# A change to a kernel

A Trainium2 kernel in Tile. Each change is traced through the code before it is run; then its result is given, and at the end why.

## The inputs

From the reference program:

~~~python
D_MODEL = 1024
BATCH = 1
SEQ = 1024
DEPTH = 1
CTX_LEN = 256
GRID_W = 64
D_CONV = 1024
CONV_W = 3
N_Q_HEADS = 8
N_KV_HEADS = 2
HEAD_DIM = 128
GROUP = N_Q_HEADS // N_KV_HEADS
ROPE_THETA = 10000.0
D_FF = 2816
Q_BLOCK = 128
EPS = 1e-6
N_MOD = 9
Q_W = N_Q_HEADS * HEAD_DIM
KV_W = N_KV_HEADS * HEAD_DIM
PIECE_WIDTHS = (D_CONV, D_CONV, D_CONV, Q_W, KV_W, KV_W, 2 * D_MODEL)
D_IN = int(sum(PIECE_WIDTHS))
SPLITS = tuple(int(s) for s in np.cumsum(PIECE_WIDTHS)[:-1])
kernel_name = "hybrid_shortconv_gqa_macaron_dit_layer"
_drawn_inputs = setup_inputs
def setup_inputs(seed: int = 0) -> dict:
    key = jax.random.key(seed)
    ks = jax.random.split(key, 24)
    def nrm(k, shape, scale):
        return jax.random.normal(k, shape, jnp.float32) * scale
    def gain(k, shape):
        return 1.0 + 0.1 * jax.random.normal(k, shape, jnp.float32)
    L = DEPTH
    return {
        "x": nrm(ks[0], (BATCH, SEQ, D_MODEL), 1.0),
        "c": nrm(ks[1], (BATCH, D_MODEL), 1.0),
        "ctx": nrm(ks[2], (BATCH, CTX_LEN, D_MODEL), 1.0),
        "c_ctx": nrm(ks[3], (D_MODEL,), 1.0),
        "w_mod": nrm(ks[4], (L, D_MODEL, N_MOD * D_MODEL), 0.5 * D_MODEL ** -0.5),
        "b_mod": nrm(ks[5], (L, N_MOD * D_MODEL), 0.02),
        "norm1_g": gain(ks[6], (L, D_MODEL)),
        "norm2_g": gain(ks[7], (L, D_MODEL)),
        "norm3_g": gain(ks[8], (L, D_MODEL)),
        "ffn1_w_in": nrm(ks[9], (L, D_MODEL, 2 * D_FF), D_MODEL ** -0.5),
        "ffn1_w_out": nrm(ks[10], (L, D_FF, D_MODEL), D_FF ** -0.5),
        "w_in": nrm(ks[11], (L, D_MODEL, D_IN), D_MODEL ** -0.5),
        "conv_w": nrm(ks[12], (L, CONV_W, D_CONV), CONV_W ** -0.5),
        "q_norm_g": gain(ks[13], (L, HEAD_DIM)),
        "k_norm_g": gain(ks[14], (L, HEAD_DIM)),
        "w_branch_conv": nrm(ks[15], (L, D_CONV, D_MODEL), D_CONV ** -0.5),
        "w_branch_attn": nrm(ks[16], (L, Q_W, D_MODEL), Q_W ** -0.5),
        "w_out": nrm(ks[17], (L, D_MODEL, D_MODEL), D_MODEL ** -0.5),
        "ffn2_w_in": nrm(ks[18], (L, D_MODEL, 2 * D_FF), D_MODEL ** -0.5),
        "ffn2_w_out": nrm(ks[19], (L, D_FF, D_MODEL), D_FF ** -0.5),
        "final_g": gain(ks[20], (D_MODEL,)),
    }
def setup_inputs(seed=0):
    import zlib
    import numpy as np
    out = dict(_drawn_inputs(seed))
    spreads = {}
    factors = {'ctx': 8.0,
     'c_ctx': 5.192,
     'b_mod': 2.722,
     'norm1_g': 3.453,
     'norm3_g': 4.015,
     'q_norm_g': 8.0,
     'k_norm_g': 8.0}
    for name, (base, spread) in spreads.items():
        noise = np.random.default_rng([zlib.crc32(name.encode()), seed]).standard_normal(out[name].shape)
        drawn = base * np.exp(spread * noise) if base else spread * noise
        out[name] = __import__('jax').numpy.asarray(drawn.astype(out[name].dtype))
    for name, factor in factors.items():
        out[name] = (out[name] * factor).astype(out[name].dtype)
    return out
~~~

## The kernel

This version passes the check below. Parts that the changes do not touch are left out, as marked.

~~~python
import math
from contextlib import ExitStack
import concourse.bass as bass
import concourse.tile as tile
from concourse import mybir
from concourse._compat import with_exitstack
from concourse.masks import make_identity
F32 = mybir.dt.float32
F32R = mybir.dt.float32r
I32 = mybir.dt.int32
AF = mybir.ActivationFunctionType
ALU = mybir.AluOpType
AX = mybir.AxisListType
PSUM = bass.MemoryType.PSUM
DRAM = bass.MemoryType.DRAM
P = 128
D = 1024
KD = D // P
L = 1024
CT = 256
FF = 2816
NH = FF // P
HD = 128
# ... lines 24 to 28 left out
O_BG, O_CG, O_VC, O_Q, O_K, O_V, O_GC, O_GA = 0, 1024, 2048, 3072, 4096, 4352, 4608, 5632
C0, C1, CC = ("l", 0, 512), ("l", 512, 512), ("c", 0, CT)
A_BUFS = 38
W_BUFS = 4
AHEAD = 2
SLOT = 1024
# ... lines 35 to 61 left out
):
    nc = tc.nc
    act, dve, pool, pe, sp = nc.scalar, nc.vector, nc.gpsimd, nc.tensor, nc.sync
    const = ctx.enter_context(tc.tile_pool(name="const", bufs=1))
    apool = ctx.enter_context(tc.tile_pool(name="apool", bufs=A_BUFS))
    wpool = ctx.enter_context(tc.tile_pool(name="wpool", bufs=5))
# ... lines 68 to 70 left out
    dram = ctx.enter_context(tc.tile_pool(name="dram", bufs=1, space=DRAM))
    n_tiles = [0]
    def uniq(s):
        n_tiles[0] += 1
        return f"{s}_{n_tiles[0]}"
    def atile(name, shape=(P, SLOT), dt=F32):
        return apool.tile(list(shape), dt, tag="A", name=uniq(name))
    def ttile(name, n=512, dt=F32):
        t = tpool.tile([P, 512], dt, tag="t", name=uniq(name))
        return t[:, :n]
    def small(name, n, dt=F32):
        return spool.tile([P, n], dt, tag=f"s{n}_{name}", name=uniq(name))
    def ps_s(n=512):
        return psum.tile([P, 512], F32, tag="s", name=uniq("ps"), bufs=5)[:, :n]
    def ps_t(n=512):
        return psum.tile([P, 512], F32, tag="t", name=uniq("pt"), bufs=2)[:, :n]
    def ps_o(n=512):
        return psum.tile([P, 512], F32, tag="o", name=uniq("po"), bufs=1)[:, :n]
    strict = [False]
    def matmul(out, w, x, start, stop, pinned=False):
        inst = pe.matmul(out, w, x, start=start, stop=stop)
        if pinned or strict[0]:
            tc.keep_in_program_order(inst)
    def load(out, in_):
        inst = sp.dma_start(out=out, in_=in_)
        if strict[0]:
            tc.keep_in_program_order(inst)
# ... lines 98 to 107 left out
    act.copy(out=ones_r[:], in_=ones[:])
# ... lines 109 to 111 left out
    def load_vectors(group, rows):
        raw = ttile("vraw", P)
# ... lines 114 to 121 left out
        dst = bcol[:] if group == "b" else cols[:, n_vec[0] : n_vec[0] + r0]
# ... lines 123 to 130 left out
    modl = const.tile([P, 72], F32, name="modl")
    modc = const.tile([P, 40], F32, name="modc")
    def split(src, hi, lo, lo_eng=None, hi_eng=None):
        if hi_eng is dve:
            dve.tensor_copy(out=hi, in_=src)
        else:
            act.copy(out=hi, in_=src)
        (lo_eng or dve).tensor_sub(out=lo, in0=src, in1=hi.bitcast(F32))
    def load_w(src, shape, lo_eng=None):
        raw = wpool.tile([P, SLOT], F32, tag="raw", name=uniq("raw"), bufs=3)
# ... lines 141 to 169 stand in the diff
        dve.tensor_scalar(
            out=y[:].bitcast(I32), in0=a.bitcast(I32), scalar1=-0.5, scalar2=1597463007.0,
            op0=ALU.mult, op1=ALU.add,
        )
        for _ in range(3):
            dve.scalar_tensor_tensor(out=t[:], in0=y[:], scalar=-0.5, in1=y[:], op0=ALU.mult, op1=ALU.mult)
            dve.tensor_mul(out=t[:], in0=t[:], in1=a)
            dve.scalar_tensor_tensor(out=y[:], in0=t[:], scalar=1.5, in1=y[:], op0=ALU.add, op1=ALU.mult)
        return y
    def rstd_cols(accs, n, dim):
        nt = n // P
        pss = ps_t(nt)
        for j in range(nt):
            for i, acc in enumerate(accs):
                matmul(
                    pss[:, j : j + 1], acc[:, j * P : (j + 1) * P], ones[:], start=(i == 0),
                    stop=(i == len(accs) - 1), pinned=True,
                )
        a = small("rs_a", nt)
        dve.tensor_scalar(out=a[:], in0=pss, scalar1=dim * EPS, scalar2=None, op0=ALU.add)
        return rsqrt_cols(a[:], nt)
    def bcast(y, n):
        pr = ps_t(n)
# ... lines 193 to 217 stand in the diff
                        )
                yield
            parts = []
            for acc in accs:
# ... lines 222 to 228 stand in the diff
                matmul(pm[:1], ones_r[:], ah, start=True, stop=False, pinned=True)
                matmul(pm[:1], ones_r[:], al, start=False, stop=True, pinned=True)
                row = ttile("mrow")
                act.copy(out=row[:1], in_=pm[:1])
                mcol = small("mcol", 4)
                for j in range(4):
                    sp.dma_start(out=mcol[:, j : j + 1], in_=row[:1, j * P : (j + 1) * P])
                c0 = m * 8 + half * 4
                dve.tensor_add(out=mod[:, c0 : c0 + 4], in0=mcol[:], in1=bcol[:, c0 : c0 + 4])
            yield
    def fetch_mod(m, half):
        raws = []
        for kk in range(KD // 2):
            raw = atile("rawm", (P, 2, 512))
            o = m * D + half * 512
            load(out=raw[:], in_=w_mod[0, kk * 256 : (kk + 1) * 256, o : o + 512].rearrange("(a p) n -> p a n", p=P))
            raws.append(raw)
        return raws
    def first_mod(m, half, raws):
        sc = silu_c[:].rearrange("p (v k) -> p k v", k=KD)
        pr = ps_s()
# ... lines 250 to 252 left out
        act.copy(out=row[:2], in_=pr[:2])
# ... lines 254 to 258 left out
        for v, mod in enumerate((modl, modc)):
            dve.tensor_add(out=mod[:, c0 : c0 + 4], in0=pv2[:, v], in1=bcol[:, c0 : c0 + 4])
    def norm_gain(name, m, gname):
        g = {}
        for s, mod in (("l", modl), ("c", modc)):
            if s == "c" and m >= 5:
                continue
            t = const.tile([P, 8], F32, name=f"{name}_{s}")
            dve.tensor_scalar(
                out=t[:], in0=mod[:, (m + 1) * 8 : (m + 2) * 8], scalar1=1.0, scalar2=math.sqrt(D),
                op0=ALU.add, op1=ALU.mult,
            )
            o = voff[gname]
            dve.tensor_mul(out=t[:], in0=t[:], in1=cols[:, o : o + 8])
            g[s] = t
        return g
    def half_gate(name, m):
        g = {}
        for s, mod in (("l", modl), ("c", modc)):
            if s == "c" and m >= 5:
                continue
            t = const.tile([P, 8], F32, name=f"{name}_{s}")
# ... lines 281 to 295 stand in the diff
        for k in range(KD):
            sq = (acc, acc2)[k] if k < 2 else ttile("sq", n)
            act.activation(out=sq, in_=xs(k, ch), func=AF.Square)
            if k >= 2:
                a, eng = ((acc, dve), (acc2, pool))[k % 2]
                eng.tensor_add(out=a, in0=a, in1=sq)
        dve.tensor_add(out=acc, in0=acc, in1=acc2)
        return acc
    def modulated_norm(xs, hh, hl, ch, gain, mod, m):
        s, o, n = ch
        acc = sum_squares(xs, ch)
        yield
        y = rstd_cols([acc], n, D)
        yield
        pr = bcast(y, n)
        for k in range(KD):
            if k == KD // 2:
                yield
            t = ttile("nt", n)
            dve.tensor_mul(out=t, in0=xs(k, ch), in1=pr)
            dve.tensor_scalar(
                out=t, in0=t, scalar1=gain[s][:, k : k + 1], scalar2=mod[s][:, m * 8 + k : m * 8 + k + 1],
                op0=ALU.mult, op1=ALU.add,
            )
            split(t, hh(k, ch), hl(k, ch), dve if k % 3 == 0 else pool)
        yield
    mods = {"l": modl, "c": modc}
    def run(steps, n=None):
        if n is None:
            for _ in steps:
                pass
# ... lines 327 to 406 stand in the diff
            self.r[i][k] = t
        def modulated(self, out, k, ch, pr):
            dve.tensor_mul(out=out, in0=self.xs(k, ch), in1=pr)
            act.activation(
# ... lines 411 to 433 stand in the diff
            sq = self.acc[0] if d == 0 else ttile("sq")
            act.activation(out=sq, in_=self.xs(d, C1), func=AF.Square)
            if d == KD - 1:
                self.acc.append(sq)
            elif d:
                dve.tensor_add(out=self.acc[0], in0=self.acc[0], in1=sq)
        def norm1(self):
            y = rstd_cols(self.acc, 512, D)
            yield
            pr = bcast(y, 512)
            yield
            for k in range(4):
                f = self.h0[k]
                t22 = ttile("h22")
                if self.plain:
                    self.r[0][k] = atile("h12", (P, 2, 512))
                    t12 = self.r[0][k][:, 0]
                else:
                    t12 = ttile("h12")
                self.modulated(t12, k, C1, pr)
                self.modulated(t22, k + 4, C1, pr)
                self.keep(3, k, t22)
                t1, t2 = ttile("nt"), ttile("nt")
                t3 = ttile("nt")
                pool.tensor_sub(out=t1, in0=t12, in1=f[:, 0])
                dve.tensor_sub(out=t3, in0=t22, in1=t12)
                self.keep(7, k, t3)
                dve.tensor_sub(out=t2, in0=t22, in1=t1)
                self.keep(5, k, t1, pool)
                self.keep(6, k, t2)
                dve.tensor_sub(out=t2, in0=t2, in1=f[:, 1])
                self.keep(4, k, t2, pool)
                yield
        def part_second(self, k):
            t = self.r[0][k]
            h = atile("r0", (P, 2, 512), F32R)
            split(t[:, 0], h[:, 0], h[:, 1])
            self.r[0][k] = h
# ... lines 472 to 519 stand in the diff
            act.copy(out=u, in_=self.product(1))
# ... lines 521 to 528 stand in the diff
                run(norm, 1)
# ... lines 530 to 541 stand in the diff
            p5 = self.product(5)
            dve.tensor_add(out=v, in0=v, in1=p5)
            dve.tensor_add(out=u, in0=u, in1=p5)
            dve.tensor_add(out=u, in0=u, in1=self.product(3))
            return u, v
        def ffn(self, w_o, gate, last_chunks, after):
            def hidden(a, b, j, ch):
                if j % 2 == 0:
                    t = atile("hid", (P, 2, 512), F32R)
                    g = t[:, 0], t[:, 1]
                else:
                    g = ttile("gh", dt=F32R), ttile("gl", dt=F32R)
                act.activation(out=a, in_=a, func=AF.Silu)
                dve.tensor_mul(out=a, in0=a, in1=b)
# ... lines 556 to 562 stand in the diff
                for j in js:
                    u, c = self.next_first()
# ... lines 565 to 577 stand in the diff
                    s, o, n = ch
                    full = (C0, C1)[o // 512]
                    a = o - full[1]
                    for dt in range(KD):
                        po = ps_s(n)
                        c = (dt % 4) * P
                        terms = []
                        for j in (2 * pr, 2 * pr + 1):
                            wt = ws[j, dt // 4]
                            gh, gl = hid[j, full]
                            terms.append((wt[:, 0, c : c + P], wt[:, 1, c : c + P], gh[:, a : a + n], gl[:, a : a + n]))
                        mm3(po, terms)
                        dve.scalar_tensor_tensor(
                            out=xs(dt, ch), in0=po, scalar=gate[:, dt : dt + 1], in1=xs(dt, ch),
                            op0=ALU.mult, op1=ALU.add,
# ... lines 593 to 599 stand in the diff
        toks = []
        for j in range(n // P):
            t = atile("xtok")
            load(out=t[:], in_=src[o + j * P : o + (j + 1) * P, :])
# ... lines 604 to 615 stand in the diff
    load_vectors("b", [("b", b_mod[0])])
    first_mod(1, 0, fetch_mod(1, 0))
# ... lines 618 to 653 stand in the diff
            run(norm1, 1)
        elif t == 3:
            run(turnc)
            load_vectors(1, [
                ("g2", norm2_g[0]), ("g3", norm3_g[0]), ("gf", final_g), ("qg", q_norm_g[0]),
# ... lines 659 to 713 stand in the diff
        a1, b1 = mix.third(u, v)
        return (C0, a0, b0), (C1, a1, b1)
    def gate(dst, j, ch, g):
        act.activation(out=g, in_=g, func=AF.Sigmoid)
        sp.dma_start(out=dst[j, :, ch[1] : ch[1] + 512], in_=g)
    for i in range(KD):
        u = atile("u")
        for ch, cg, vc in mixed():
            dve.tensor_mul(out=u[:, ch[1] : ch[1] + 512], in0=cg, in1=vc)
        run(normc2, 1)
        for ch, bg, gc in mixed():
# ... lines 725 to 728 left out
            for j in (0, 2):
                a, b = max(o, 1 - j), min(o + 512, L + 1 - j)
                ya = y[:, a - o : b - o]
                dve.scalar_tensor_tensor(
                    out=ya, in0=u[:, a + j - 1 : b + j - 1], scalar=col(f"w{j}", i), in1=ya, op0=ALU.mult, op1=ALU.add
                )
            dve.tensor_mul(out=y, in0=y, in1=bg)
            sp.dma_start(out=yd[i, :, o : o + 512], in_=y)
        if i % 2:
            for ch, g0, g1 in mixed():
                gate(gad, i - 1, ch, g0)
                gate(gad, i, ch, g1)
# ... lines 741 to 749 stand in the diff
            for h in range(2)
        ]
    def proj_256(ps, w, ch, o):
        mm3(ps, [
            (h_hi(k, ch)[:, o : o + P], h_lo(k, ch)[:, o : o + P], w[k // 4][0][:, k % 4], w[k // 4][1][:, k % 4])
# ... lines 755 to 757 left out
    v_hi = [atile("vh", (P, 4, 256), F32R) for _ in range(2)]
# ... lines 759 to 765 left out
        ch = CC if kt < 2 else C0 if kt < 6 else C1
# ... lines 767 to 772 left out
        sp.dma_start(out=rope_t[i][:], in_=rope[i])
# ... lines 774 to 778 left out
    def heads2(w, ch, g, dst):
# ... lines 780 to 782 left out
        for b in range(nt // 2):
            ps = ps_s()
# ... lines 785 to 820 left out
        for h in range(2):
            pt = ps_t(n)
            for j in range(nt):
                src = xt[j // 2][:, (j % 2) * 256 + h * HD : (j % 2) * 256 + (h + 1) * HD]
# ... lines 825 to 833 left out
        for ch in (C0, C1):
# ... lines 835 to 845 left out
    before = iter(())
# ... lines 847 to 850 left out
        before = h
# ... lines 852 to 854 left out
    for ch in (C0, C1):
# ... lines 856 to 862 left out
        for ch in (C0, C1):
# ... lines 864 to 878 left out
    class Unit:
        def __init__(self, hd, ch):
            self.hd, self.ch, self.g = hd, ch, hd // (NQ // NKV)
        def begin(self):
            o = self.ch[1]
            self.qs = wpool.tile([P, 2, 512], F32R, tag="wl", name=uniq("qs"), bufs=W_BUFS)
            split(q_f[self.hd][:, o : o + 512], self.qs[:, 0], self.qs[:, 1])
            self.pc = atile("pc", (P, 4, CT))
            self.pl = []
            self.rsum = small("rsum", 4)
        def scores(self, qt):
# ... lines 890 to 894 left out
            parts = [(self.pc[:, qt], sx)]
# ... lines 896 to 899 left out
                pl = wpool.tile([P, SLOT], F32, tag="raw", name=uniq("pl"), bufs=3)
# ... lines 901 to 903 left out
            for j in range(2):
                ps = ps_s()
# ... lines 906 to 913 left out
        def turn(self, kt):
            pt = ps_t()
            for qt in range(4):
                src = self.pc[:, qt, kt * P : (kt + 1) * P] if kt < 2 else self.pl[qt][:, (kt - 2) * P : (kt - 1) * P]
                transpose(pt[:, qt * P : (qt + 1) * P], src)
            pts = wpool.tile([P, 2, 512], F32R, tag="wh", name=uniq("pts"), bufs=W_BUFS)
            split(pt, pts[:, 0], pts[:, 1])
            return pts
        def values(self, kt, pts):
            if kt == 0:
                self.po = ps_o()
            po = self.po
# ... lines 926 to 929 left out
        def output(self):
# ... lines 931 to 934 left out
            pr = ps_t()
# ... lines 936 to 941 left out
        def second(self):
            turned = {}
            for kt in range(10 + AHEAD):
                if kt < 10:
                    turned[kt] = self.turn(kt)
                if kt >= AHEAD:
                    self.values(kt - AHEAD, turned.pop(kt - AHEAD))
                yield
            self.output()
# ... lines 951 to 953 left out
    def merge(j, ch):
# ... lines 955 to 958 left out
        sp.dma_start(out=ga, in_=gad[j, :, o : o + 512])
        sp.dma_start(out=z, in_=zd[j, :, o : o + 512])
        ps = ps_s()
# ... lines 962 to 973 left out
    for u in units[1:]:
        before = units[units.index(u) - 1].second()
        u.begin()
        for qt in range(4):
            u.scores(qt)
            run(before, 3)
        run(before)
    before = units[-1].second()
    run(before, 4)
    merge(0, C0)
    run(before, 4)
    merge(1, C0)
    run(before)
    for j in range(KD):
# ... lines 988 to 1006 stand in the diff
            ])
            dve.scalar_tensor_tensor(
                out=xs(d, ch), in0=ps, scalar=modl[:, 40 + d : 41 + d], in1=xs(d, ch), op0=ALU.mult, op1=ALU.add
            )
            if ch == C1:
                fast.square(d)
                if d in (0, 1):
                    run(first, 1)
# ... lines 1015 to 1020 left out
    def final(ch):
        s, o, n = ch
        acc = sum_squares(xs, ch)
# ... lines 1024 to 1030 left out
        for j in range(n // P):
            ot = atile("ot")
            for half in range(2):
                pt = ps_s()
# ... lines 1035 to 1042 left out
    last_chunks = (C0, ("l", 512, 256), ("l", 768, 256))
# ... lines 1044 to 1070 left out
def kernel(**inputs):
# ... lines 1072 to 1078 left out
    for name in _INS:
        a = _np.ascontiguousarray(inputs[name])
        arrays[f"in_{name}_dram"] = a
        args.append(nc.dram_tensor(f"in_{name}_dram", a.shape, _mybir.dt.from_np(a.dtype), kind="ExternalInput").ap())
    a = _rope_tables()
    arrays["in_rope_dram"] = a
    args.append(nc.dram_tensor("in_rope_dram", a.shape, _mybir.dt.from_np(a.dtype), kind="ExternalInput").ap())
    for i, (shape, dtype) in enumerate(_OUTS):
        dt = _mybir.dt.from_np(_np.dtype(dtype))
        args.append(nc.dram_tensor(f"out_{i}_dram", shape, dt, kind="ExternalOutput").ap())
# ... lines 1089 to 1093 left out
~~~

## The check

Each version is built for the chip and then run in the instruction-level simulator with its race detector on. The run must end, and the outputs must be finite and agree with the reference within bounds. A version can fail by a data race, a semaphore race, a deadlock, NaN or inf, wrong values, a read of memory that it has not written, or a refusal by the build. The simulator fills memory that was never written with NaN and refuses most reads of bytes that still belong to an earlier tile. Tile gives a tile its slot at its first write; tiles of one tag take their slots in the order in which the code first writes them, while other ready work may be reordered; a deadlock over slots is found when the kernel is built.

## Change 1, to the kernel above

~~~diff
--- before.py
+++ after.py
@@ -141,29 +141,19 @@
         hi = wpool.tile([P, SLOT], F32R, tag="wh", name=uniq("wh"), bufs=W_BUFS)
         lo = wpool.tile([P, SLOT], F32R, tag="wl", name=uniq("wl"), bufs=W_BUFS)
         a, b = shape
-        load(out=raw[:].rearrange("p (a b) -> p a b", a=a), in_=src)
-        split(raw[:], hi[:], lo[:], lo_eng)
-        v = lambda t: t[:].rearrange("p (a b) -> p a b", a=a)
+        n = a * b
+        v = lambda t: t[:, :n].rearrange("p (a b) -> p a b", a=a)
+        load(out=v(raw), in_=src)
+        split(raw[:, :n], hi[:, :n], lo[:, :n], lo_eng)
         return v(hi), v(lo)
     def load_cols(w, o, lo_eng=None):
         return load_w(w[:, o : o + P].rearrange("(k p) n -> p k n", p=P), (KD, P), lo_eng)
-    def load_rows(w, r, lo_eng=None):
-        return load_w(w[r : r + P, :].rearrange("p (k n) -> p k n", n=P), (KD, P), lo_eng)
     def mm3(ps, terms, k0=0, k1=None):
         last = len(terms) - 1
         for i, (wh, wl, xh, xl) in list(enumerate(terms))[k0:k1]:
             matmul(ps, wh, xh, start=(i == 0), stop=False)
             matmul(ps, wh, xl, start=False, stop=False)
             matmul(ps, wl, xh, start=False, stop=(i == last))
-    def mm3_together(groups, tick):
-        half = len(groups[0][1]) // 2
-        for k in range(half):
-            for ps, terms in groups:
-                mm3(ps, terms, k, k + 1)
-            tick()
-        for ps, terms in groups:
-            mm3(ps, terms, half)
-            tick()
     def rsqrt_cols(a, n):
         y = small("rs_y", n)
         t = small("rs_t", n)
@@ -193,25 +183,18 @@
         for j in range(n // P):
             transpose(pr[:, j * P : (j + 1) * P], y[:, j : j + 1].to_broadcast([P, P]), pinned=True)
         return pr
-    def later_mod(m, raws=None):
+    def later_mod(m):
         nv = 2 if m < 5 else 1
         for half in range(2):
             accs = [ttile(f"macc{v}") for v in range(nv)]
             o = m * D + half * 512
             for k in range(KD):
-                if raws is not None:
-                    raw = raws[half][k // 2][:, k % 2]
-                else:
-                    raw = ttile("rawm")
-                    load(out=raw, in_=w_mod[0, k * P : (k + 1) * P, o : o + 512])
+                raw = ttile("rawm")
+                load(out=raw, in_=w_mod[0, k * P : (k + 1) * P, o : o + 512])
                 for v in range(nv):
                     s = silu_c[:, v * 8 + k : v * 8 + k + 1]
                     if k == 0:
                         dve.tensor_scalar(out=accs[v], in0=raw, scalar1=s, scalar2=None, op0=ALU.mult)
-                    elif m == 2 and v == 1:
-                        t = ttile("mprod")
-                        act.activation(out=t, in_=raw, func=AF.Copy, scale=s)
-                        pool.tensor_add(out=accs[v], in0=accs[v], in1=t)
                     else:
                         dve.scalar_tensor_tensor(
                             out=accs[v], in0=raw, scalar=s, in1=accs[v], op0=ALU.mult, op1=ALU.add
@@ -222,7 +205,7 @@
                 ah, al = ttile("acch", dt=F32R), ttile("accl", dt=F32R)
                 split(acc, ah, al)
                 parts.append((ah, al))
-            for _ in range(3 if m == 2 else 6):
+            for _ in range(6):
                 yield
             for (ah, al), mod in zip(parts, (modl, modc)):
                 pm = ps_t()
@@ -281,15 +264,22 @@
             dve.tensor_scalar(out=t[:], in0=mod[:, m * 8 : (m + 1) * 8], scalar1=0.5, scalar2=None, op0=ALU.mult)
             g[s] = t
         return g
-    class Stream:
-        def __init__(self, name, dt, n_lat=KD, ctx_too=True):
-            self.lat = [atile(f"{name}l{k}", dt=dt) for k in range(n_lat)]
-            self.ctx = [atile(f"{name}c{k}", dt=dt) for k in range(2)] if ctx_too else None
+    class Latents:
+        def __init__(self, name):
+            self.name, self.t = name, {}
+        def pair(self, k, i):
+            if (k, i) not in self.t:
+                self.t[k, i] = atile(self.name, (P, 2, 512))
+            return self.t[k, i]
         def __call__(self, k, ch):
             s, o, n = ch
-            if s == "l":
-                return self.lat[k][:, o : o + n]
-            return self.ctx[k // 4][:, (k % 4) * CT : (k % 4 + 1) * CT]
+            a = o % 512
+            return self.pair(k % 4, o // 512)[:, k // 4, a : a + n]
+    class Context:
+        def __init__(self, name, dt=F32):
+            self.t = [atile(name, (P, 4, CT), dt) for _ in range(2)]
+        def __call__(self, k, ch=CC):
+            return self.t[k // 4][:, k % 4]
     def sum_squares(xs, ch):
         n = ch[2]
         acc, acc2 = ttile("sq_acc", n), ttile("sq_acc2", n)
@@ -327,80 +317,22 @@
         else:
             for _ in range(n):
                 next(steps, None)
-    def ffn(xs, hh, hl, w_i, w_o, gate, chunks, tick, last_chunks=None, after=lambda ch, d: None, ws0=None):
-        for pr in range(NH // 2):
-            js = (2 * pr, 2 * pr + 1)
-            hid, ws, slots = {}, {}, {}
-            def terms(j, i, ch):
-                wh, wl = ws[j][i]
-                return [(wh[:, k], wl[:, k], hh(k, ch), hl(k, ch)) for k in range(KD)]
-            def hidden(j, ch, pa, pb):
-                n = ch[2]
-                if n == CT:
-                    if "c" not in slots:
-                        slots["c"] = atile("hidc", (P, 4, CT), F32R)
-                    g = slots["c"][:, 2 * (j % 2) : 2 * (j % 2) + 2]
-                else:
-                    g = atile("hid", (P, 2, 512), F32R)[:]
-                hid[j, ch] = g
-                sa = ttile("sa", n)
-                act.activation(out=sa, in_=pa, func=AF.Silu)
-                dve.tensor_mul(out=sa, in0=sa, in1=pb)
-                split(sa, g[:, 0], g[:, 1])
-            def products(j, ch):
-                pa, pb = ps_s(ch[2]), ps_s(ch[2])
-                mm3(pa, terms(j, 0, ch))
-                tick(pr)
-                mm3(pb, terms(j, 1, ch))
-                hidden(j, ch, pa, pb)
-                tick(pr)
-            def weights(j):
-                ws[j] = load_cols(w_i, j * P), load_cols(w_i, FF + j * P)
-            if pr == 0:
-                ws.update(ws0 or {})
-                for j in js:
-                    if j not in ws:
-                        weights(j)
-                for ch in chunks:
-                    if ch == C0:
-                        pab = [ps_s() for _ in range(4)]
-                        mm3_together([(pab[i], terms(js[i // 2], i % 2, ch)) for i in range(4)], lambda: tick(0))
-                        for i, j in enumerate(js):
-                            hidden(j, ch, pab[2 * i], pab[2 * i + 1])
-                    else:
-                        for j in js:
-                            products(j, ch)
-            else:
-                for j in js:
-                    weights(j)
-                    for ch in chunks:
-                        products(j, ch)
-            wo = [load_rows(w_o, j * P) for j in js]
-            for ch in chunks if pr < NH // 2 - 1 or last_chunks is None else last_chunks:
-                s, o, n = ch
-                full = ch if s == "c" else (C0, C1)[o // 512]
-                a = o - full[1]
-                for d in range(KD):
-                    po = ps_s(n)
-                    mm3(po, [
-                        (
-                            wo[i][0][:, d], wo[i][1][:, d],
-                            hid[j, full][:, 0, a : a + n], hid[j, full][:, 1, a : a + n],
-                        )
-                        for i, j in enumerate(js)
-                    ])
-                    dve.scalar_tensor_tensor(
-                        out=xs(d, ch), in0=po, scalar=gate[s][:, d : d + 1], in1=xs(d, ch),
-                        op0=ALU.mult, op1=ALU.add,
-                    )
-                    if pr == NH // 2 - 1:
-                        after(ch, d)
+    def out_pieces(w, js):
+        ws = {}
+        for j in js:
+            t = wpool.tile([P, SLOT], F32, tag="raw", name=uniq("raw"), bufs=3)
+            load(t[:], w[j * P : (j + 1) * P, :])
+            for half in range(2):
+                wt = wpool.tile([P, 2, 512], F32R, tag="wh", name=uniq("wo"), bufs=W_BUFS)
+                split(t[:, half * 512 : (half + 1) * 512], wt[:, 0], wt[:, 1])
+                ws[j, half] = wt
+        return ws
     class Winograd:
-        FIRST = 3
-        def __init__(self, xs, gain, mod, m, pairs, plain=False):
+        def __init__(self, xs, gain, mod, m, pairs, plain=False, ahead=3, with_side=False):
             self.xs, self.gain, self.mod, self.m, self.plain = xs, gain, mod, m, plain
             self.r = {i: [None] * 4 for i in range(8)}
-            self.source, self.ahead = self.lefts(pairs), []
+            self.n_ahead, self.side, self.started, self.n_left = ahead, None, [], 0
+            self.source, self.ready = self.lefts(pairs, with_side), []
         def keep(self, i, k, src, lo_eng=None):
             t = atile(f"r{i}", (P, 2, 512), F32R)
             split(src, t[:, 0], t[:, 1], lo_eng)
@@ -411,23 +343,19 @@
                 out=out, in_=out, func=AF.Identity, scale=self.gain[:, k : k + 1],
                 bias=self.mod[:, self.m * 8 + k : self.m * 8 + k + 1],
             )
-        def norm0(self):
+        def norm0(self, in_place=False):
             acc = sum_squares(self.xs, C0)
             yield
             y = rstd_cols([acc], 512, D)
             yield
             pr = bcast(y, 512)
-            self.h0 = []
-            for k in range(4):
-                f = atile("h0", (P, 2, 512))
-                self.h0.append(f)
-                for i in range(2):
-                    self.modulated(f[:, i], k + 4 * i, C0, pr)
-                self.keep(1, k, f[:, 0])
-                self.keep(2, k, f[:, 1], pool)
-                if k == 1:
-                    yield
-            yield
+            self.h0 = [self.xs.pair(k, 0) if in_place else atile("h0", (P, 2, 512)) for k in range(4)]
+            for i in range(2):
+                for k in range(4):
+                    h = self.h0[k][:, i]
+                    self.modulated(h, k + 4 * i, C0, pr)
+                    self.keep(1 + i, k, h, pool if i else None)
+                yield
         def square(self, d):
             if d == 0:
                 self.acc = [ttile("sq_acc")]
@@ -472,48 +400,61 @@
         def parts(self, k, ch):
             t = self.r[(1, 2, 0, 3)[2 * (ch == C1) + k // 4]][k % 4]
             return t[:, 0], t[:, 1]
-        def lefts(self, pairs):
+        def lefts(self, pairs, with_side):
             def cols(src):
                 t = wpool.tile([P, SLOT], F32, tag="raw", name=uniq("raw"), bufs=3)
                 load(t[:].rearrange("p (k n) -> p k n", n=P), src.rearrange("(k p) n -> p k n", p=P))
                 return t[:, :512], t[:, 512:]
             def parts(src):
-                t = wpool.tile([P, 2, 512], F32R, tag="wl", name=uniq("wl"), bufs=W_BUFS)
+                tag = "wh" if 4 <= self.n_left < 2 * self.n_ahead - 2 else "wl"
+                self.n_left += 1
+                t = wpool.tile([P, 2, 512], F32R, tag=tag, name=uniq(tag), bufs=W_BUFS)
                 split(src, t[:, 0], t[:, 1])
                 return t
-            def rest(a, b):
+            def rest(a, b, side):
                 s1, s2, s3 = ttile("s1"), ttile("s2"), ttile("s3")
                 pool.tensor_add(out=s1, in0=b[0], in1=b[1])
                 pool.tensor_sub(out=s2, in0=s1, in1=a[0])
                 yield parts(s2)
                 pool.tensor_sub(out=s3, in0=a[0], in1=b[0])
                 yield parts(s3)
+                if side:
+                    yield parts(b[0])
                 yield parts(b[1])
                 yield parts(s1)
                 pool.tensor_sub(out=s2, in0=a[1], in1=s2)
                 yield parts(s2)
-            for a, _ in pairs[: self.FIRST]:
+            n = self.n_ahead
+            for a, _ in pairs[:n]:
                 yield from map(parts, cols(a))
             for j, (wa, wb) in enumerate(pairs):
                 a, b = cols(wa), cols(wb)
-                if j >= self.FIRST:
+                if j >= n:
                     yield from map(parts, a)
-                yield from rest(a, b)
+                yield from rest(a, b, with_side and j >= n)
+                if with_side and j < n:
+                    yield from map(parts, a + b)
         def prefetch(self, n):
-            while len(self.ahead) < n:
+            while len(self.ready) < n:
                 w = next(self.source, None)
                 if w is None:
                     break
-                self.ahead.append(w)
+                self.ready.append(w)
+        def left(self):
+            self.prefetch(4)
+            return self.ready.pop(0)
+        def terms(self, ps, w, i, k):
+            r = self.r[i][k]
+            wh, wl = (w[:, v, k * P : (k + 1) * P] for v in range(2))
+            matmul(ps, wh, r[:, 0], start=k == 0, stop=False)
+            matmul(ps, wh, r[:, 1], start=False, stop=False)
+            matmul(ps, wl, r[:, 0], start=False, stop=k == 3)
         def product(self, i):
-            self.prefetch(4)
-            w, ps = self.ahead.pop(0), ps_s()
+            w, ps = self.left(), ps_s()
             for k in range(4):
-                r = self.r[i][k]
-                wh, wl = (w[:, v, k * P : (k + 1) * P] for v in range(2))
-                matmul(ps, wh, r[:, 0], start=k == 0, stop=False)
-                matmul(ps, wh, r[:, 1], start=False, stop=False)
-                matmul(ps, wl, r[:, 0], start=False, stop=k == 3)
+                self.terms(ps, w, i, k)
+            if self.side:
+                self.side(i, w)
             return ps
         def first(self):
             u, c = ttile("u"), ttile("c")
@@ -521,8 +462,7 @@
             dve.tensor_add(out=c, in0=u, in1=self.product(2))
             return u, c
         def start(self, norm):
-            self.started = []
-            for _ in range(self.FIRST):
+            for _ in range(self.n_ahead):
                 t = wpool.tile([P, 2, 512], F32, tag="wh", name=uniq("uc"), bufs=W_BUFS)
                 u, c = t[:, 0], t[:, 1]
                 act.copy(out=u, in_=self.product(1))
@@ -530,12 +470,31 @@
                 dve.tensor_add(out=c, in0=u, in1=self.product(2))
                 self.started.append((u, c))
             run(norm)
+        def start_together(self, tick):
+            n = self.n_ahead
+            self.prefetch(2 * n)
+            ws = [self.ready.pop(0) for _ in range(2 * n)]
+            ps, uc = [ps_s() for _ in range(n)], [atile("uc", (P, 2, 512)) for _ in range(n)]
+            for k in range(4):
+                for j in range(n):
+                    self.terms(ps[j], ws[2 * j], 1, k)
+                tick()
+            for j in range(n):
+                act.copy(out=uc[j][:, 0], in_=ps[j])
+                p2 = ps_s()
+                for k in range(4):
+                    self.terms(p2, ws[2 * j + 1], 2, k)
+                dve.tensor_add(out=uc[j][:, 1], in0=uc[j][:, 0], in1=p2)
+                self.started.append((uc[j][:, 0], uc[j][:, 1]))
+                tick()
         def next_first(self):
             return self.started.pop(0) if self.started else self.first()
         def second(self, u):
             v, b = ttile("v"), ttile("b")
             dve.tensor_add(out=u, in0=u, in1=self.product(6))
             dve.tensor_add(out=v, in0=u, in1=self.product(7))
+            if self.side:
+                self.side(0, self.left())
             dve.tensor_sub(out=b, in0=v, in1=self.product(4))
             return v, b
         def third(self, u, v):
@@ -556,7 +515,7 @@
                 split(a, *g)
                 hid[j, ch] = g
             for pr in range(NH // 2):
-                hid, ws = {}, {}
+                hid = {}
                 js = (2 * pr, 2 * pr + 1)
                 if pr == 0:
                     self.start(self.norm1())
@@ -565,13 +524,7 @@
                     v, b = self.second(u)
                     hidden(c, b, j, C0)
                     hidden(*self.third(u, v), j, C1)
-                for j in (2 * pr, 2 * pr + 1):
-                    t = wpool.tile([P, SLOT], F32, tag="raw", name=uniq("raw"), bufs=3)
-                    load(t[:], w_o[j * P : (j + 1) * P, :])
-                    for half in range(2):
-                        wt = wpool.tile([P, 2, 512], F32R, tag="wh", name=uniq("wo"), bufs=W_BUFS)
-                        split(t[:, half * 512 : (half + 1) * 512], wt[:, 0], wt[:, 1])
-                        ws[j, half] = wt
+                ws = out_pieces(w_o, js)
                 if pr < NH // 2 - 1:
                     self.prefetch(3)
                 for ch in (C0, C1) if pr < NH // 2 - 1 else last_chunks:
@@ -593,7 +546,7 @@
                         )
                         if pr == NH // 2 - 1:
                             after(ch, dt)
-    xs = Stream("x", F32)
+    xs, xc = Latents("x"), Context("xc")
     def fetch_tokens(ch):
         s, o, n = ch
         src = x[0] if s == "l" else ctxt[0]
@@ -604,12 +557,12 @@
             toks.append(t)
         return toks
     def turn_tokens(ch, toks, on_act=False):
-        n = ch[2]
+        s, o, n = ch
         for k in range(KD):
             pt = (ps_o if k % 2 else ps_t)(n)
             for j, t in enumerate(toks):
                 transpose(pt[:, j * P : (j + 1) * P], t[:, k * P : (k + 1) * P])
-            (act.copy if on_act or k % 2 else dve.tensor_copy)(out=xs(k, ch), in_=pt)
+            (act.copy if on_act or k % 2 else dve.tensor_copy)(out=(xc if s == "c" else xs)(k, ch), in_=pt)
             if k % 2:
                 yield
     strict[0] = True
@@ -618,36 +571,48 @@
     t0 = fetch_tokens(C0)
     raws = fetch_mod(1, 1)
     run(turn_tokens(C0, t0))
-    h_hi, h_lo = Stream("h1h", F32R), Stream("h1l", F32R)
+    def column_pairs(w, offsets):
+        return [tuple(w[:, o : o + P] for o in ab) for ab in offsets]
+    ffn_offsets = [(j * P, FF + j * P) for j in range(NH)]
+    half1 = Winograd(xs, None, modl, 0, column_pairs(ffn1_w_in[0], ffn_offsets), ahead=4, with_side=True)
     gain1 = {}
-    norm0, norm1, normc = (modulated_norm(xs, h_hi, h_lo, ch, gain1, mods, 0) for ch in (C0, C1, CC))
+    norm0, norm1 = half1.norm0(), half1.norm1()
     run(norm0, 1)
     first_mod(1, 1, raws)
     gain1.update(norm_gain("gain1", 0, "g1"))
-    w0 = {0: (load_cols(ffn1_w_in[0], 0), load_cols(ffn1_w_in[0], FF))}
+    half1.gain = gain1["l"]
+    half1.prefetch(4)
     run(norm0, 1)
     first_mod(0, 0, fetch_mod(0, 0))
     t1 = fetch_tokens(C1)
-    w0[1] = load_cols(ffn1_w_in[0], P, pool), load_cols(ffn1_w_in[0], FF + P, pool)
+    half1.prefetch(8)
     raws = fetch_mod(0, 1)
     tx = fetch_tokens(CC)
-    raws2 = []
     run(norm0, 1)
     run(turn_tokens(C1, t1, True))
     turnc = turn_tokens(CC, tx)
-    gate1 = {}
+    hc_hi, hc_lo = [], []
+    normc = modulated_norm(xc, lambda k, ch: hc_hi[0](k), lambda k, ch: hc_lo[0](k), CC, gain1, mods, 0)
+    xd = dram.tile([KD, P, L], F32, name="xd")
+    cxd = dram.tile([2, P, 4 * CT], F32, name="cxd")
+    hd = dram.tile([NH, P, L], F32, name="hd")
+    zd = dram.tile([KD, P, L], F32, name="zd")
+    yd = dram.tile([KD, P, L], F32, name="yd")
+    gcd = dram.tile([KD, P, L], F32, name="gcd")
+    gad = dram.tile([KD, P, L], F32, name="gad")
     def all_later_mods():
-        yield from later_mod(2, raws2)
-        gate1.update(half_gate("gate1", 2))
-        for m in range(3, 9):
+        for m in range(2, 9):
             yield from later_mod(m)
-    steps, ticks = all_later_mods(), [0]
-    def tick1(pr):
+    def put(ch):
+        for k in range(KD):
+            sp.dma_start(out=xd[k, :, ch[1] : ch[1] + 512], in_=xs(k, ch))
+    ticks, steps = [0], all_later_mods()
+    def tick1():
         ticks[0] += 1
         t = ticks[0]
         if t == 1:
-            raws2.append(fetch_mod(2, 0))
-            run(norm1, 1)
+            for d in range(KD):
+                half1.square(d)
         elif t == 2:
             first_mod(0, 1, raws)
             run(norm0)
@@ -659,55 +624,148 @@
                 ("kg", k_norm_g[0]), ("w0", conv_w[0, 0]), ("w1", conv_w[0, 1]), ("w2", conv_w[0, 2]),
             ])
         elif t == 4:
+            run(norm1, 1)
+        elif t == 5:
+            put(C0)
             run(norm1)
-            raws2.append(fetch_mod(2, 1))
-        elif t == 6:
-            run(normc, 1)
-        elif t == 9:
-            run(normc, 1)
-        elif t == 10:
+            put(C1)
+            for i in range(2):
+                sp.dma_start(out=cxd[i], in_=xc.t[i][:].rearrange("p a b -> p (a b)"))
+    half1.start_together(tick1)
+    strict[0] = False
+    run(normc, 2)
+    c_acc = []
+    hid_c = {}
+    def side(j):
+        pc = ps_o()
+        def do(i, w):
+            if i not in (0, 1, 2, 4):
+                return
+            dst, k0 = pc[:, :CT] if i in (1, 2) else pc[:, CT:], 4 * (i in (2, 4))
+            for k in range(4):
+                wh, wl = (w[:, v, k * P : (k + 1) * P] for v in range(2))
+                xh, xl = hc_hi[0](k0 + k), hc_lo[0](k0 + k)
+                matmul(dst, wh, xh, start=k0 + k == 0, stop=False)
+                matmul(dst, wh, xl, start=False, stop=False)
+                matmul(dst, wl, xh, start=False, stop=k0 + k == 7)
+            if i == 4:
+                if j % 2 == 0:
+                    hid_c[j // 2] = atile("hidc", (P, 4, CT), F32R)
+                g = hid_c[j // 2]
+                sa = ttile("sa", CT)
+                act.activation(out=sa, in_=pc[:, :CT], func=AF.Silu)
+                dve.tensor_mul(out=sa, in0=sa, in1=pc[:, CT:])
+                split(sa, g[:, 2 * (j % 2)], g[:, 2 * (j % 2) + 1])
+        return do
+    def spill(a, b, j, ch):
+        act.activation(out=a, in_=a, func=AF.Silu)
+        dve.tensor_mul(out=a, in0=a, in1=b)
+        sp.dma_start(out=hd[j, :, ch[1] : ch[1] + 512], in_=a)
+    for j in range(NH):
+        late = bool(half1.started)
+        half1.side = None if late else side(j)
+        u, c = half1.next_first()
+        v, b = half1.second(u)
+        spill(c, b, j, C0)
+        spill(*half1.third(u, v), j, C1)
+        if j == 0:
+            hc_hi.append(Context("h1ch", F32R))
+            hc_lo.append(Context("h1cl", F32R))
             run(normc)
-        if t >= 5:
-            run(steps, 1 + t % 2 if pr else 2 if t < 11 else 4 if t < 14 else 1)
-        if t == 10:
-            strict[0] = False
-    gain2 = {}
+        if late:
+            do = side(j)
+            for i in (1, 2, 0, 4):
+                do(i, half1.left())
+        if j >= 2:
+            run(steps, 9)
+        if j % 2:
+            ws = out_pieces(ffn1_w_out[0], (j - 1, j))
+            if j < NH - 1:
+                half1.prefetch(3)
+            if j == 1:
+                c_acc.append(Context("cacc"))
+            g = hid_c.pop(j // 2)
+            for d in range(0, KD, 2):
+                po = ps_s()
+                for e in range(2):
+                    cc = ((d + e) % 4) * P
+                    mm3(po[:, e * CT : (e + 1) * CT], [
+                        (ws[i, d // 4][:, 0, cc : cc + P], ws[i, d // 4][:, 1, cc : cc + P], g[:, 2 * (i % 2)], g[:, 2 * (i % 2) + 1])
+                        for i in (j - 1, j)
+                    ])
+                acc = c_acc[0].t[d // 4][:, d % 4 : d % 4 + 2].rearrange("p a b -> p (a b)")
+                if j == 1:
+                    act.copy(out=acc, in_=po)
+                else:
+                    dve.tensor_add(out=acc, in0=acc, in1=po)
+    gate1 = half_gate("gate1", 2)
+    for d in range(0, KD, 2):
+        t = ttile("cx")
+        src = cxd[d // 4, :, (d % 4) * CT : (d % 4 + 2) * CT]
+        sp.dma_start(out=t, in_=src)
+        for e in range(2):
+            te = t[:, e * CT : (e + 1) * CT]
+            dve.scalar_tensor_tensor(
+                out=te, in0=c_acc[0](d + e), scalar=gate1["c"][:, d + e : d + e + 1], in1=te, op0=ALU.mult, op1=ALU.add
+            )
+        sp.dma_start(out=src, in_=t)
     wi = w_in[0]
-    mix_pairs = []
+    mix_offsets = []
     for i in range(KD):
-        mix_pairs += [(O_CG + i * P, O_VC + i * P), (O_BG + i * P, O_GC + i * P)]
+        mix_offsets += [(O_CG + i * P, O_VC + i * P), (O_BG + i * P, O_GC + i * P)]
         if i % 2:
-            mix_pairs.append((O_GA + (i - 1) * P, O_GA + i * P))
-    mix = Winograd(xs, None, modl, 3, [tuple(wi[:, o : o + P] for o in ab) for ab in mix_pairs], plain=True)
-    h_ctx = [[atile("h2c", dt=F32R) for _ in range(2)] for _ in range(2)]
-    xd = dram.tile([KD, P, L], F32, name="xd")
-    zd = dram.tile([KD, P, L], F32, name="zd")
-    yd = dram.tile([KD, P, L], F32, name="yd")
-    gcd = dram.tile([KD, P, L], F32, name="gcd")
-    gad = dram.tile([KD, P, L], F32, name="gad")
-    def ctx_part(i):
-        return lambda k, ch: h_ctx[i][k // 4][:, (k % 4) * CT : (k % 4 + 1) * CT]
-    norms2 = mix.norm0()
-    normc2 = modulated_norm(xs, ctx_part(0), ctx_part(1), CC, gain2, mods, 3)
-    def after1(ch, d):
-        if ch == C1:
-            if d == 0:
-                run(steps)
-                gain2.update(norm_gain("gain2", 3, "g2"))
-                mix.gain = gain2["l"]
-            mix.square(d)
-            sp.dma_start(out=xd[d], in_=xs.lat[d][:])
-            if d in (1, 2):
-                run(norms2, 1)
-            if d == 3:
-                run(norms2)
-        if ch == CC and d == 0:
-            after1.n1 = mix.norm1()
-            mix.prefetch(4)
-        if ch == CC and d in (1, 5):
-            run(after1.n1, 1)
-    ffn(xs, h_hi, h_lo, ffn1_w_in[0], ffn1_w_out[0], gate1, (C0, C1, CC), tick1, after=after1, ws0=w0)
-    mix.start(after1.n1)
+            mix_offsets.append((O_GA + (i - 1) * P, O_GA + i * P))
+    xs = Latents("x1")
+    mix = Winograd(xs, None, modl, 3, column_pairs(wi, mix_offsets), plain=True)
+    norms2, norm1, gain2 = mix.norm0(in_place=True), mix.norm1(), {}
+    for ch in (C0, C1):
+        o = ch[1]
+        for k in range(KD):
+            sp.dma_start(out=xs(k, ch), in_=xd[k, :, o : o + 512])
+        hs = []
+        for j in range(NH):
+            raw, h = ttile("hraw"), atile("hid", (P, 2, 512), F32R)
+            sp.dma_start(out=raw, in_=hd[j, :, o : o + 512])
+            split(raw, h[:, 0], h[:, 1])
+            hs.append(h)
+        n_done = 0
+        for ds in ((0, 1, 2), (3, 4, 5), (6, 7)):
+            ps = {d: ps_s() for d in ds}
+            for j0, j1 in ((0, 8), (8, 16), (16, NH)):
+                for d in ds:
+                    wh, wl = load_w(
+                        ffn1_w_out[0][j0 * P : j1 * P, d * P : (d + 1) * P].rearrange("(k p) n -> p k n", p=P),
+                        (j1 - j0, P),
+                    )
+                    for j in range(j0, j1):
+                        w, v = wh[:, j - j0], wl[:, j - j0]
+                        matmul(ps[d], w, hs[j][:, 0], start=j == 0, stop=False)
+                        matmul(ps[d], w, hs[j][:, 1], start=False, stop=False)
+                        matmul(ps[d], v, hs[j][:, 0], start=False, stop=j == NH - 1)
+                    n_done += 1
+                    if ch == C0:
+                        run(steps, 4)
+                    elif n_done == 1:
+                        run(steps)
+                        gain2.update(norm_gain("gain2", 3, "g2"))
+                        mix.gain = gain2["l"]
+                    elif n_done in (2, 4, 6, 8):
+                        run(norms2, 1)
+            for d in ds:
+                dve.scalar_tensor_tensor(
+                    out=xs(d, ch), in0=ps[d], scalar=gate1["l"][:, d : d + 1], in1=xs(d, ch),
+                    op0=ALU.mult, op1=ALU.add,
+                )
+                sp.dma_start(out=xd[d, :, o : o + 512], in_=xs(d, ch))
+                if ch == C1:
+                    mix.square(d)
+    mix.prefetch(4)
+    mix.start(norm1)
+    h_ctx = Context("h2ch", F32R), Context("h2cl", F32R)
+    xc = Context("xc2")
+    for i in range(2):
+        sp.dma_start(out=xc.t[i][:].rearrange("p a b -> p (a b)"), in_=cxd[i])
+    normc2 = modulated_norm(xc, h_ctx[0], h_ctx[1], CC, gain2, mods, 3)
     def mixed():
         u, a0 = mix.next_first()
         v, b0 = mix.second(u)
@@ -741,9 +799,9 @@
     for k in range(4):
         mix.part_second(k)
     def h_hi(k, ch):
-        return ctx_part(0)(k, ch) if ch == CC else mix.parts(k, ch)[0]
+        return h_ctx[0](k) if ch == CC else mix.parts(k, ch)[0]
     def h_lo(k, ch):
-        return ctx_part(1)(k, ch) if ch == CC else mix.parts(k, ch)[1]
+        return h_ctx[1](k) if ch == CC else mix.parts(k, ch)[1]
     def load_256(o):
         return [
             load_w(wi[h * 512 : (h + 1) * 512, o : o + 256].rearrange("(k p) n -> p k n", p=P), (4, 256))
@@ -988,19 +1046,16 @@
         for ch in (C0, C1):
             if (j, ch) not in ((0, C0), (1, C0)):
                 merge(j, ch)
-    xs = Stream("x2", F32, ctx_too=False)
+    xs = Latents("x2")
     gain3 = norm_gain("gain3", 6, "g3")
     gate3 = half_gate("gate3", 8)
-    fast = Winograd(xs, gain3["l"], modl, 6, [
-        tuple(ffn2_w_in[0][:, o : o + P] for o in (j * P, FF + j * P)) for j in range(NH)
-    ])
+    fast = Winograd(xs, gain3["l"], modl, 6, column_pairs(ffn2_w_in[0], ffn_offsets))
     first = fast.norm0()
     for ch in (C0, C1):
         o = ch[1]
         for d in range(KD):
             w = load_cols(w_out[0], d * P)
-            if ch == C0:
-                load(xs.lat[d][:], xd[d])
+            load(xs(d, ch), xd[d, :, o : o + 512])
             ps = ps_s()
             mm3(ps, [
                 (w[0][:, k], w[1][:, k], m_hi[k][:, o : o + 512], m_lo[k][:, o : o + 512]) for k in range(KD)
~~~

### Trace

1. The hunks in order.
- `load_w` takes widths below SLOT; `load_rows` and `mm3_together` go. Tags "raw", "wh", "wl".
- `later_mod` loses `raws` and the `m == 2` path. Tag "t".
- `Stream` becomes `Latents` (pairs written lazily, tag "A") and `Context` (2 A tiles).
- `ffn` is replaced by `out_pieces`, tags "raw" and "wh".
- `Winograd` gains `ahead`, `with_side`, `n_left`, `ready`, `left`, `terms`; `parts` picks "wh" or "wl" by a count.
- `norm0` gets `in_place` and yields per half.
- `start_together` is new: four PSUM tiles of tag "s" open at once, eight lefts held.
- The first half becomes `half1` with `ahead=4, with_side=True`, new ticks, the DRAM tiles `cxd` and `hd`, the context as a side product in `ps_o`, and a later pass over `hd`.
- `mix` and `fast` use `Latents`; `xd` is read per chunk.

2. `load_w`: does a partial tile leave unwritten bytes that are read? `split(raw[:, :n], hi[:, :n], lo[:, :n], lo_eng)` and `v` use the same `n`. For (8, P) n = 1024, for (6, P) n = 768, and `range(16, 22)` indexes 0 to 5 only. No read passes `n`.

3. `later_mod`: every k now takes the `dve.scalar_tensor_tensor` path, with `accs[v]` written at k = 0. `raw` is loaded in the same trip. This one is plain.

4. `Latents`: pair(k % 4, o // 512) holds k in [:, 0] and k + 4 in [:, 1]. `turn_tokens` writes all eight k of C0 (4 tiles) and later C1 (4 tiles) before `norm0` and `square` read them. For the 256-wide chunk at 768, a = 768 % 512 = 256, in range. `xc` is written at tick 3 by `run(turnc)`, before `run(normc, 2)`. Writers exist for both.

5. `norm0`: does each half find its gain and modulation? `gain1` is built after `first_mod(1, 1, raws)`, and `half1.gain` is set next. The third advance follows `first_mod(0, 0, ...)` and handles i = 0, writing r1. The rest runs at tick 2 after `first_mod(0, 1, raws)` and writes r2. The first product of `start_together` reads r1 and `p2` reads r2 after four ticks. The order of the writers suits them.

6. Tag "A" at its likely worst. r1 to r7 give 28 tiles (r0 is not kept when not plain). At j = 0, after the first output, there remain 3 uc, `xc` 2, hc 4, 28 r and one hidc, 38 at most, and `normc` ends before hidc is needed. `A_BUFS = 38`. At j = 1: 28 + 2 + 4 + 1 + 2 = 37. The printed lines show no overflow.

7. Tag "s" in `start_together`: four `ps`, plus `first_mod`'s `pr` as the fifth, of bufs=5. Each `p2` follows an `act.copy` that empties `ps[j]`. No cycle there.

8. The weights of `start_together`. Is there a slot for each left that must be live? The lines are `self.prefetch(2 * n)` and `ws = [self.ready.pop(0) for _ in range(2 * n)]` with n = 4, so eight lefts. The tag is `"wh" if 4 <= self.n_left < 2 * self.n_ahead - 2 else "wl"`; the upper bound is 2·4 − 2 = 6. By hand:
- n_left 0, 1, 2, 3: "wl".
- n_left 4, 5: "wh".
- n_left 6, 7: "wl".
So six tiles go to "wl", whose `bufs=W_BUFS` is 4. Left 6 is the fifth and left 7 the sixth. "wh" holds just two.

9. When does one of lefts 0 to 3 release? The loop is `for k in range(4): for j in range(n): self.terms(ps[j], ws[2 * j], 1, k)`. Trip k = 0 reads ws[0], ws[2], ws[4], ws[6]. So left 6 is read in the first trip, at j = 3. Left 0 is read last at k = 3, j = 0; left 2 at k = 3, j = 1; lefts 1 and 3 only in the `p2` loops, after all of k. None of the four has its last reader before the k = 0, j = 3 matmul.

10. Could PE run ahead to k = 3 of j = 0 and so free left 0? `terms` goes through `matmul`, which does `if pinned or strict[0]: tc.keep_in_program_order(inst)`. `strict[0] = True` is set before the first-half code, and `strict[0] = False` stands only after `half1.start_together(tick1)`. So the matmul of k = 0, j = 3 must come before that of k = 3, j = 0.
The cycle is: left 6's first write, the `act.copy` in `split`, needs a "wl" slot; the slot needs left 0's reader at k = 3; that reader is behind the matmul of k = 0, j = 3; that matmul reads left 6.

11. Is there another way out? The tile of left 6 asks for its own slot through `tag=tag`, and `bufs=5` on `wpool` is overridden by `bufs=W_BUFS`. Earlier "wl" users, if any, would only take more slots. `prefetch(8)` merely traces the write earlier; a slot comes at the first write, and no other tag is tried. The cycle stands on every schedule.
For `ahead=3` the bound is 4, so no left goes to "wh", but `start` there consumes its lefts in order, one product at a time, and four slots serve.

12. The remaining places, briefly. Side product: lefts come as 1, 2, 6, 7, 0, 4 and `do` fills `pc[:, :CT]` (i = 1, 2) before `pc[:, CT:]` starts (i = 0). The Trainium skill's PSUM page says a `first_mm` clears bits over the bank, not data, so the finished left half survives. The two `e` halves of `po` are likewise one after the other. For late j, the lefts follow as a0, a1, b0, b1, matching `(1, 2, 0, 4)`.

13. `hd` and `xd`: each is written by `spill` or `put` for all j, k and both chunks before the second pass reads it; the dependency on the DRAM tiles is the framework's to track. `cxd` is rewritten and then read into `xc2`. These come after the cycle in any case.

14. Weighing: the shapes, writers and PSUM groups traced above hold, while the "wl" demand of step 8 with the pinned order of step 10 blocks all schedules. It is met when slots are allocated at build, before any value exists. The forecast is a deadlock over "wl" slots in `start_together`.

Verdict before the run: it deadlocks (chance of passing: 5 in 100).

### Result

The version deadlocked.

~~~text
DeadlockException: Deadlock detected!
Tile wl_70_324 (needed by I-325, InstTensorCopy from kernel.py::137) is waiting for a slot of tag 'wl' of pool 'wpool' (bufs=4); all of that tag's slots are held by wl_46_247, wl_47_250, wl_49_255, wl_50_258.
Tile raw_228_1025 (needed by I-1026, InstDMACopy from kernel.py::95) is waiting for a slot of tag 'raw' of pool 'wpool' (bufs=3); all of that tag's slots are held by raw_195_850, raw_196_852, raw_69_322.
If the tiles on a line above must be live at the same time, raise bufs= for their tag or give some of them another tag.
  line 1144, in kernel: with _tile.TileContext(nc) as tc:
~~~

## Trying a fix

Steps 8 to 10 found this: wl_70_324 is left 6, and lefts 0 to 3 (wl_46_247, wl_47_250, wl_49_255, wl_50_258) hold the four "wl" slots. The waiting raw_228_1025 follows from raw_69_322, left 6's unread source. Lefts 6 and 7 need the two idle "wh" slots.

~~~diff
--- before.py
+++ after.py
@@ -407,5 +407,5 @@
                 return t[:, :512], t[:, 512:]
             def parts(src):
-                tag = "wh" if 4 <= self.n_left < 2 * self.n_ahead - 2 else "wl"
+                tag = "wh" if 4 <= self.n_left < 2 * self.n_ahead else "wl"
                 self.n_left += 1
                 t = wpool.tile([P, 2, 512], F32R, tag=tag, name=uniq(tag), bufs=W_BUFS)
~~~

With n = 4, lefts 0 to 3 fill "wl" and 4 to 7 fill "wh", so all eight are live together. With n = 3, lefts 4 and 5 now join the "uc" tiles in "wh": two lefts and two "uc" tiles make four, and the third "uc" is written after left 4 is read. The remaining risk is a hidden fault in the tightly filled "A" tag, which peaks at 38 of 38 in the `hd` pass. Chance of passing: 85 in 100.

The patched version passed the check.

The run confirms that the bound was the only fault the check met, and that "wh" has room for lefts 4 and 5 of the `ahead=3` streams too; it was not run on a chip. The patch cures the fault: eight lefts get four slots of each tag, with no order added and no part of the change given up. The printed code shows no other place to mend. The pass does not prove the forecast's count of 38 for "A".

## Why change 1 failed

The deciding rule is Tile's: a tile takes its slot at its first write, as the check's text states, and a tag has no more than its `bufs` slots, as the message shows for "wl". Before the change no loop held eight lefts at once: `start` used each left in one product and then let it go, so four "wl" slots sufficed.

On a chip. The build stops while the instructions are being ordered, so no program exists and nothing reaches a chip.

The trace in hindsight. The forecast was right, for the real cause; steps 8 to 10 decided it, and the patched version's pass agrees.

Step 3 is false in its words "every k now takes the `dve.scalar_tensor_tensor` path": k = 0 takes `dve.tensor_scalar`, so seven of the eight k take it. Nothing hung on this.

The trace did not foresee the "raw" line, which likely follows from the first. The claims on tag "A", tag "s", the side product and `hd` in steps 6, 7, 12 and 13 are not reached by the failure; the patched version, which shares those lines, passed with them.

To carry over. Where a change holds several tiles at once, count by hand how many go to each tag, with the real parameter value in the tag condition, and compare with `bufs`. Where the count is higher, ask whether some held tile's last reader can run before the waiting tile is needed; here the program order of the matmuls forbade it.
